# A change to a kernel

A Trainium2 kernel in Tile. Each change is traced through the code before it is run; then its result is given, and at the end why.

## The inputs

From the reference program:

~~~python
D_MODEL = 1024
BATCH = 1
SEQ = 256
DEPTH = 2
N_MIXERS = 2
ROPE_THETA = 500000.0
ROT_DIM = 16
Q_BLOCK = 128
NORM_EPS = 1e-6
NEG_INF = -1e30
DA_HEAD_DIM = 64
DA_V_DIM = 2 * DA_HEAD_DIM
DA_HEADS = D_MODEL // DA_V_DIM
NSA_HEAD_DIM = 64
NSA_HEADS = D_MODEL // NSA_HEAD_DIM
NSA_KV_GROUPS = 2
NSA_HEADS_PER_GROUP = NSA_HEADS // NSA_KV_GROUPS
NSA_CMP_BLOCK = 32
NSA_CMP_STRIDE = 16
NSA_CMP_HIDDEN = 4 * NSA_HEAD_DIM
NSA_SEL_BLOCK = 64
NSA_TOP_N = 16
NSA_WINDOW = 512
NSA_FORCE = 1e4
NSA_IN_DIM = NSA_HEADS * NSA_HEAD_DIM + 6 * NSA_KV_GROUPS * NSA_HEAD_DIM + 3 * NSA_HEADS
MOE_GROUPS = 4
MOE_EXPERTS_PER_GROUP = 8
MOE_EXPERTS = MOE_GROUPS * MOE_EXPERTS_PER_GROUP
MOE_TOP_K = 2
MOE_HIDDEN = D_MODEL // 4
N_MEM = 256
MLSTM_HEADS = 4
MLSTM_HEAD_DIM = D_MODEL // 16
MLSTM_WIDTH = MLSTM_HEADS * MLSTM_HEAD_DIM
MLSTM_CHUNK = 64
MLSTM_CONV = 4
CONF_CHANNELS = D_MODEL // 4
CONF_KERNEL = 31
FOX_HEADS = 8
FOX_HEAD_DIM = D_MODEL // 16
FOX_BLOCK = 128
def setup_inputs(seed=0):
    out = dict(first_inputs(seed))
    for name, value in second_inputs(seed + 1).items():
        if name != "x":
            out[name + "_2"] = value
    return out
def setup_inputs(seed=0):
    import zlib
    import numpy as np
    out = dict(_drawn_inputs(seed))
    spreads = {}
    factors = {'nsa_cmp_pos': 4.171,
     'nsa_cmp_b1': 8.0,
     'moe_b_group': 4.867,
     'moe_b_expert': 2.715,
     'mlstm_conv_b_2': 3.1,
     'mlstm_b_i_2': 64.0,
     'conf_ln_w_2': 3.873,
     'conf_ln_b_2': 2.941,
     'norm_xattn_w_2': 4.175,
     'norm_mem_w_2': 3.564,
     'norm_final_w_2': 8.416,
     'norm_ffn_w_2': 3.726}
    for name, (base, spread) in spreads.items():
        noise = np.random.default_rng([zlib.crc32(name.encode()), seed]).standard_normal(out[name].shape)
        drawn = base * np.exp(spread * noise) if base else spread * noise
        out[name] = __import__('jax').numpy.asarray(drawn.astype(out[name].dtype))
    for name, factor in factors.items():
        out[name] = (out[name] * factor).astype(out[name].dtype)
    return out
~~~

## The kernel

This version passes the check below. Parts that the changes do not touch are left out, as marked.

~~~python
import math
from contextlib import ExitStack
import concourse.bass as bass
import concourse.tile as tile
from concourse import mybir
from concourse.bass import ds
import concourse._compat as _compat
def _warn_once_fixed(msg, *args, **kwargs):
    kwargs.pop("level", None)
_compat.warn_once_per_call_stack = _warn_once_fixed
_compat.log.warn_once_per_call_stack = _warn_once_fixed
try:
# ... lines 13 to 22 left out
OP = mybir.AluOpType
AX = mybir.AxisListType
PSUM = bass.MemoryType.PSUM
NEG = -1e30
CAP = 64
# ... lines 28 to 62 left out
class Kernel:
# ... lines 64 to 70 left out
        if key is not None and key in self.ready:
# ... lines 72 to 89 left out
    def cols(self, w, c0, n):
        return self.get(8, n, [(None, w.rearrange("(p j) n -> p j n", j=8)[:, :, c0:c0 + n])])
    def rows(self, w, c, n=2):
        return self.get(n, w.shape[1], [(None, w[c * 128:(c + n) * 128, :].rearrange("(j p) n -> p j n", p=128))])
    def pieces(self, specs):
        for key, a, b, srcs, perm in specs:
            src = self.get(a, b, srcs, key=key)
            h = max(1, 1024 // b)
            for i in range(0, a, h):
# ... lines 99 to 103 left out
                if perm:
                    for c in range(2):
                        pv = lambda z: z.rearrange("p j (c h d) -> p j c h d", c=2, h=2)[:, :, c]
                        sv = s.rearrange("p j (h c d) -> p j h c d", c=2, h=2)[:, :, :, c]
                        self.nc.scalar.activation(pv(hi), sv, AF.Copy)
                        eng.tensor_tensor(out=pv(lo), in0=sv, in1=pv(hi).bitcast(F32), op=OP.subtract)
                else:
                    self.nc.scalar.activation(hi, s, AF.Copy)
# ... lines 112 to 114 left out
                    if m:
                        self.nc.gpsimd.tensor_tensor(out=fl[:, h * b - m:], in0=fs[:, h * b - m:],
                                                     in1=fh[:, h * b - m:], op=OP.subtract)
                    if m < h * b:
                        self.nc.vector.tensor_tensor(out=fl[:, :h * b - m], in0=fs[:, :h * b - m],
                                                     in1=fh[:, :h * b - m], op=OP.subtract)
# ... lines 121 to 139 left out
    def cspec(self, key, w, c0, n=256, perm=False):
        return key, 8, n, [(None, w.rearrange("(p j) n -> p j n", j=8)[:, :, c0:c0 + n])], perm
    def rspec(self, key, w, c, n=2):
        return key, n, w.shape[1], [(None, w[c * 128:(c + n) * 128, :].rearrange("(j p) n -> p j n", p=128))], False
    def mm3(self, out, l, r, start, stop):
        mm = self.nc.tensor.matmul
        mm(out, l[0], r[0], start=start, stop=False, skip_group_check=True)
        mm(out, l[0], r[1], start=False, stop=False, skip_group_check=True)
        mm(out, l[1], r[0], start=False, stop=stop, skip_group_check=True)
    def split_act(self, hi, lo, src):
        self.nc.scalar.activation(hi, src, AF.Copy)
        self.nc.vector.tensor_tensor(out=lo, in0=src, in1=hi.bitcast(F32), op=OP.subtract)
    def setup(self):
# ... lines 153 to 184 left out
        V = nc.vector
        self.ident = c.tile([128, 128], F32, name="ident")
        V.tensor_scalar(self.ident, jp, 0.0, None, op0=OP.is_equal)
        self.identb = c.tile([128, 128], BF, name="identb")
        V.tensor_copy(self.identb, self.ident)
        self.cmask = c.tile([128, 128], BF, name="cmask")
        V.tensor_scalar(self.cmask, jp, 0.0, NEG, op0=OP.is_gt, op1=OP.mult)
        self.before = c.tile([128, 128], BF, name="before")
        V.tensor_scalar(self.before, jp, 0.0, None, op0=OP.is_gt)
        self.tri = c.tile([128, 256], F32, name="tri")
        V.memset(self.tri, 1.0)
        V.tensor_scalar(self.tri[:, 0:128], jp, 0.0, None, op0=OP.is_ge)
# ... lines 197 to 231 left out
        V.tensor_copy(self.cb, ca[:, :, None].to_broadcast([128, 8, 32]))
        self.pidx = pidx
    def rope_tables(self, psum, P):
        nc, c, V, A = self.nc, self.const, self.nc.vector, self.A
# ... lines 236 to 250 left out
        V.tensor_scalar(ang, pos, freq, None, op0=OP.mult)
# ... lines 252 to 254 left out
        V.tensor_scalar(n, n, big, None, op0=OP.subtract)
# ... lines 256 to 267 left out
        V.tensor_tensor(out=a2, in0=a2, in1=ang, op=OP.max)
# ... lines 269 to 272 left out
        for o in (0, 64):
            V.tensor_scalar(self.swap[:, o:o + 8], self.ident[:, o + 8:o + 16], -1.0, None, op0=OP.mult)
            V.tensor_copy(self.swap[:, o + 8:o + 16], self.ident[:, o:o + 8])
    def rope(self, dst, src, n, ps):
        nc, V = self.nc, self.nc.vector
        nc.tensor.matmul(ps, self.swap, src, start=True, stop=True)
        cb = self.cosT[:, None, :].to_broadcast([128, n, 256])
        sb = self.sinT[:, None, :].to_broadcast([128, n, 256])
        V.tensor_tensor(out=dst, in0=src, in1=cb, op=OP.mult)
        V.tensor_tensor(out=src, in0=ps, in1=sb, op=OP.mult)
        V.tensor_tensor(out=dst, in0=dst, in1=src, op=OP.add)
    def ada(self, l, s, bcast=None, slack=False):
        nc, V = self.nc, self.nc.vector
# ... lines 286 to 303 left out
        nc.scalar.activation(m, ps, AF.Copy)
# ... lines 305 to 313 left out
        else:
            for b in range(2):
# ... lines 316 to 321 left out
                nc.scalar.activation(bcast[:, b * 512:(b + 1) * 512], ps, AF.Copy)
# ... lines 323 to 327 left out
        V = self.nc.vector
# ... lines 329 to 346 left out
    def diag(self, r, d=None):
        d = d or self.tmp.tile([128, 2, 128], F32, name="diag", tag="diag", bufs=1)
        for t in range(2):
            self.nc.vector.tensor_scalar(d[:, t], self.ident, r[:, t:t + 1], None, op0=OP.mult)
# ... lines 351 to 366 left out
    def scaled_hl(self, hi, lo, ps, scale):
        self.nc.scalar.activation(hi, ps, AF.Copy, scale=scale)
        self.nc.vector.scalar_tensor_tensor(lo, ps, scale, hi.bitcast(F32), op0=OP.mult, op1=OP.subtract)
    def norm_T(self, banks, hl, scale, bias=None, d=None):
        nc, V = self.nc, self.nc.vector
        d = d or self.diag(self.rstd())
        for j in range(8):
# ... lines 374 to 383 left out
            else:
                nc.scalar.activation(z, ps, AF.Identity, scale=sj, bias=bias[:, j:j + 1])
                nc.scalar.activation(hi, z, AF.Copy)
            V.tensor_tensor(out=lo, in0=z, in1=hi.bitcast(F32), op=OP.subtract)
    def norm_f(self, banks, f, r, scale, bias=None):
        nc, V = self.nc, self.nc.vector
# ... lines 390 to 452 left out
        V = self.nc.vector
# ... lines 454 to 467 left out
        nc, V = self.nc, self.nc.vector
        V.tensor_reduce(nmx, ps, axis=AX.X, op=OP.max, negate=True)
# ... lines 470 to 474 left out
    def add_mask(self, s):
        self.nc.tensor.matmul(s[:, 0:384].rearrange("p (b k) -> p b k", k=128)[:, 0::2, :], self.identb,
                              self.cmask[:, None, :].to_broadcast([128, 2, 128]), start=False, stop=True,
                              skip_group_check=True)
    def causal_softmax(self, s, pool, bufs=2):
        nc, V = self.nc, self.nc.vector
# ... lines 481 to 483 left out
        for qt in range(2):
# ... lines 485 to 494 left out
    def transposed(self, ps, pool, a0, a1, bufs=2):
        nc = self.nc
        pt = ps.tile([128, 512], F32, name="pt", tag="pt", bufs=bufs)[:, 0:384].rearrange("p (a b) -> p a b", a=3)
        nc.tensor.transpose(pt[:, 0], a0, self.ident)
        for kt in range(2):
            nc.tensor.transpose(pt[:, 1 + kt], a1[:, kt * 128:(kt + 1) * 128], self.ident)
        aT = pool.tile([128, 3, 128], F32, name="aT", tag="aT", bufs=4)
        nc.scalar.activation(aT, pt, AF.Copy)
        return aT
    def diff(self, g1):
        nc, V, A, tc = self.nc, self.nc.vector, self.A, self.tc
# ... lines 506 to 508 left out
        with ExitStack() as ph:
# ... lines 510 to 520 left out
            with ExitStack() as ph1:
# ... lines 522 to 539 left out
                def raws(p, scale):
                    raw = P1.tile([128, 2, 256], F32, name="raw", tag="raw", bufs=2)
                    nc.scalar.activation(raw, p, AF.Copy, scale=scale)
                    return raw
                def roped(key, raw):
                    d = P1.tile([128, 2, 256], F32, name="qk", tag="qk", bufs=4)
                    self.rope(d, raw, 2, mm())
                    QK[key] = d
                def proj(u):
# ... lines 549 to 559 left out
                    nc.scalar.activation(v, p, AF.Copy)
# ... lines 561 to 563 left out
                def qk(h):
# ... lines 565 to 568 left out
                    for qt in range(2):
                        for cc in range(2):
                            r = slice(64 * cc, 64 * cc + 64)
                            nc.tensor.matmul(s[:, cc, 128 * qt:128 + 256 * qt], q[r, hh, qt * 128:(qt + 1) * 128],
                                             k[r, hh, :128 * (qt + 1)], start=qt == 0, stop=False,
                                             skip_group_check=True)
# ... lines 575 to 582 left out
                def tr(h):
                    aw = S.pop(h)
                    pt = ps.tile([128, 3, 128], F32, name="pt", tag="pt", bufs=1)
                    nc.tensor.transpose(pt[:, 0], aw[0], self.ident)
                    for kt in range(2):
                        nc.tensor.transpose(pt[:, 1 + kt], aw[1][:, kt * 128:(kt + 1) * 128], self.ident)
                    aT = P1.tile([128, 3, 128], F32, name="aT", tag="aT", bufs=2)
                    nc.scalar.activation(aT, pt, AF.Copy)
# ... lines 591 to 601 left out
                def norm(u):
# ... lines 603 to 608 left out
                    o = P.tile([128, 4, 128], F32, name="on", tag="on", bufs=2)
                    V.tensor_tensor(out=o, in0=po, in1=r[:, :, None].to_broadcast([128, 4, 128]), op=OP.mult)
                    on[u] = o
                def post(u, p):
                    for q in range(2):
                        for t in range(2):
                            nc.tensor.transpose(p[:, q, t * 128:(t + 1) * 128], on[u][:, 2 * q + t], self.ident)
# ... lines 616 to 626 left out
                V.tensor_tensor(out=nlam, in0=ls[:, 1:2], in1=ls[:, 0:1], op=OP.subtract)
                V.tensor_scalar(nlam, nlam, lam_init, None, op0=OP.subtract)
# ... lines 629 to 677 left out
    def route_prep(self, n, scale, shift, pb):
        V = self.nc.vector
        if shift is not None:
            for j in range(8):
                self.nc.tensor.matmul(pb[:, 0:n], shift[:, j:j + 1].to_broadcast([128, 128]), self.rw[:, j, 0:n],
# ... lines 683 to 685 left out
        V.tensor_tensor(out=rw, in0=rw, in1=scale[:, :, None].to_broadcast([128, 8, n]), op=OP.mult)
    def route_rows(self, n, xT, banks, pl, fill=None):
        self.pl = pl.rearrange("p (t n) -> p t n", t=2)
        def after(t):
# ... lines 690 to 692 left out
            for g in range(2):
                for j in range(4):
                    self.nc.tensor.transpose(pts[g][:, j], self.x[:, t, 4 * g + j::8], self.ident)
            for g in range(2):
                if t and g == 0:
                    self.nc.vector.tensor_copy(xT[:, t, 0:4], pts[g])
                else:
                    self.nc.scalar.activation(xT[:, t, 4 * g:4 * g + 4], pts[g], AF.Copy)
# ... lines 701 to 709 left out
        V, pl = self.nc.vector, self.pl
# ... lines 711 to 724 left out
        V = self.nc.vector
        V.tensor_scalar(self.rsc, self.modT[:, 6 * l + 4], 1.0, None, op0=OP.add)
        V.tensor_tensor(out=self.rsc, in0=self.rsc, in1=self.normT[:, 2 * l + 1], op=OP.mult)
        self.route_prep(36, self.rsc, self.modT[:, 6 * l + 3], pb)
    def rank_slots(self, P, ps, sel, selb, n, between):
        nc, V = self.nc, self.nc.vector
# ... lines 731 to 737 left out
        V.scalar_tensor_tensor(slot, rk, 1.0, sel, op0=OP.add, op1=OP.mult)
# ... lines 739 to 741 left out
        nc, V = self.nc, self.nc.vector
        over = P.tile([128, 2, n], F32, name="over")
        V.tensor_scalar(over, slot, float(cap), None, op0=OP.is_ge)
# ... lines 745 to 750 left out
    def normed_rows(self, P, xnh, xnl, tiles=(0, 1)):
        nc = self.nc
        for t in range(2):
            r = self.rr[:, t:t + 1]
            nc.scalar.activation(xnh[:, t], self.x[:, t], AF.Copy, scale=r)
            if t in tiles:
                xf = P.tile([128, 1024], F32, name="xf", bufs=len(tiles))
                nc.scalar.activation(xf, self.x[:, t], AF.Copy, scale=r)
                nc.gpsimd.tensor_tensor(out=xnl[:, t], in0=xf, in1=xnh[:, t].bitcast(F32), op=OP.subtract)
    def top2(self, P, le, n, iota):
        V = self.nc.vector
# ... lines 762 to 766 left out
        for i in range(2):
# ... lines 768 to 773 left out
            if i == 0:
                V.tensor_tensor(out=d, in0=m8[:, :, 1], in1=m8[:, :, 0], op=OP.subtract)
# ... lines 776 to 778 left out
        self.nc.scalar.activation(P.tile([128, 1], F32, name="warm"), self.zero, AF.Silu)
        return oh, e
    def chosen(self, P, oh, n):
        V = self.nc.vector
        sel = P.tile([128, 2, n], F32, name="sel")
        V.tensor_tensor(out=sel, in0=oh[0], in1=oh[1], op=OP.add)
# ... lines 785 to 788 left out
        V = self.nc.vector
        w0 = P.tile([128, 2], F32, name="w0")
        w1 = P.tile([128, 2], F32, name="w1")
        V.tensor_scalar(w0, e, 1.0, None, op0=OP.add)
# ... lines 793 to 795 left out
        V.tensor_tensor(out=w1, in0=w0, in1=e, op=OP.mult)
# ... lines 797 to 801 left out
    def general(self, ov, n, hT, scale, shift, combo, wg, wu, wd, ff, gate):
        nc, V, tc = self.nc, self.nc.vector, self.tc
        nch = ff // 256
        with ExitStack() as ph:
# ... lines 806 to 808 left out
            with tc.If(flag > 0):
                self.norm_f(self.banks(ps, *[("gT", 1)] * 8), hT, self.rr, scale, shift)
                with tc.For_i(0, n, 1) as e:
                    fe = nc.values_load(ov[0:1, ds(e, 1)], min_val=0, max_val=1)
                    with tc.If(fe > 0):
                        acc = [[ps.tile([128, 512], F32, name=f"gacc{t}{h}") for h in range(2)] for t in range(2)]
                        for c in range(nch):
                            pt = ps.tile([128, 2, 256], F32, name="gpt")
                            for t in range(2):
# ... lines 818 to 829 left out
                                for q in range(2):
                                    nc.tensor.transpose(pt[:, q, t * 128:(t + 1) * 128], sg[:, q::2], self.ident)
                            aT = P.tile([128, 2, 256], F32, name="gaT")
                            nc.scalar.activation(aT, pt, AF.Copy)
# ... lines 834 to 858 left out
    def moe(self, l, g2, more, mid=None, late=None):
        nc, V, A, tc = self.nc, self.nc.vector, self.A, self.tc
        wg, wu, wd = A["moe_w_gate"][l], A["moe_w_up"][l], A["moe_w_down"][l]
        with ExitStack() as ph:
# ... lines 863 to 872 left out
            def onehot(o):
                t_ = PO.tile([128, 2, 4, CAP], F32R, name="oho", tag="oho", bufs=2)
                for t in range(2):
                    V.tensor_tensor(out=t_[:, t], in0=self.iota[:, None, 0:CAP].to_broadcast([128, 4, CAP]),
                                    in1=slot[:, t, 4 * o:4 * o + 4, None].to_broadcast([128, 4, CAP]), op=OP.is_equal)
# ... lines 878 to 892 left out
            def prep(p, pt):
                o, q = divmod(p, 2)
                oh = OHS[o][:, :, q * 128:(q + 1) * 128].bitcast(F32)
                for t in range(2):
                    nc.tensor.transpose(pt[:, t * 128:(t + 1) * 128], oh[:, t], self.ident)
# ... lines 898 to 953 left out
            def gate_up(p):
# ... lines 955 to 957 left out
                for i, nm in enumerate("gu"):
                    for j in range(8):
                        for ex in range(2):
                            c0 = (2 * q + ex) * CAP
                            nc.tensor.matmul(pgu[64 * ex:64 * ex + 64, i], HT[o][:, j, c0:c0 + CAP],
# ... lines 963 to 969 left out
            def tr(p):
                sg = AT[p]
                pt = ps.tile([128, 2, 256], F32, name="pat", tag="y0")
                for q in range(2):
                    nc.tensor.transpose(pt[:, q, 0:128], sg[:, q::2], self.ident)
                aT = P.tile([128, 2, 128], F32, name="aT", tag="maT", bufs=2)
                nc.scalar.activation(aT, pt[:, :, 0:128], AF.Copy)
                AT[p] = aT
            YY = {}
            def down(p):
# ... lines 980 to 990 left out
                for h in range(2):
                    nc.scalar.activation(yh[:, h], y[h], AF.Copy)
                    V.tensor_tensor(out=yl[:, h], in0=y[h], in1=yh[:, h].bitcast(F32), op=OP.subtract)
# ... lines 994 to 1035 left out
    def nsa(self, g1, more_ctx, more):
        nc, V, A, ada = self.nc, self.nc.vector, self.A, self.ada_fill
        w_in, w_out = A["nsa_w_in"][0], A["nsa_w_out"][0]
        w_in3 = w_in.rearrange("(p j) n -> p j n", j=8)
        def two(key, c0, c1, perm=False):
            return key, 8, 256, [(lambda z: z[:, :, 0:128], w_in3[:, :, c0:c0 + 128]),
# ... lines 1042 to 1048 left out
        with ExitStack() as ph:
# ... lines 1050 to 1076 left out
            def raws(p, scale=1.0):
                raw = P1.tile([128, 2, 256], F32, name="raw", tag="raw")
                nc.scalar.activation(raw, p, AF.Copy, scale=scale)
                return raw
            def roped(d, raw):
                self.rope(d, raw, 2, mm())
            def proj(i):
                p = mm()
                yield from self.features(("q", i), p, hT)
                raw = raws(p, 0.125)
                yield
                d = P1.tile([128, 2, 256], F32, name="q", tag="q", bufs=3)
                roped(d, raw)
# ... lines 1090 to 1093 left out
            def cmp_attn(B):
                for g in range(2):
# ... lines 1096 to 1104 left out
                    V.tensor_tensor(out=pcx, in0=sv[:, :, 0], in1=cm[:, :, None, :].to_broadcast([128, 2, 4, 32]),
# ... lines 1106 to 1108 left out
                    V.tensor_tensor(out=pcf, in0=pcf, in1=mx[:, :, None].to_broadcast([128, 8, 32]), op=OP.subtract)
# ... lines 1110 to 1115 left out
                    V.tensor_tensor(out=m4, in0=m4, in1=rv[:, :, None].to_broadcast([128, 2, 4]), op=OP.mult)
                    V.tensor_tensor(out=pcf, in0=pcf, in1=mx[:, :, None].to_broadcast([128, 8, 32]), op=OP.mult)
                    PC[B, g] = pcx
                    yield
                for g in range(2):
                    pt = mm()
                    for t in range(2):
                        nc.tensor.transpose(pt[:, 0, t * 128:(t + 1) * 128],
                                            PC[B, g][:, t].rearrange("p c n -> p (c n)"), self.ident)
                    pcT = P1.tile([128, 256], F32, name="pcT", tag=f"pcT{g}", bufs=1)
                    nc.scalar.activation(pcT, pt[:, 0], AF.Copy)
                    PC[B, g] = pcT
                    yield
            with ExitStack() as pa:
# ... lines 1130 to 1135 left out
                nc.scalar.activation(kcv, p, AF.Copy)
                idr = PA.tile([128, 2, 2, 64], F32, name="idr")
                for r in range(2):
                    V.tensor_copy(idr[:, :, r], self.ident.rearrange("p (g d) -> p g d", g=2))
                sel = PA.tile([128, 2, 32], F32, name="sel")
                i4 = self.ident.rearrange("p (v h q) -> p v h q", v=2, h=2)
                V.tensor_tensor(out=sel, in0=i4[:, :, 0], in1=i4[:, :, 1], op=OP.add)
                blk = PA.tile([128, 4], F32, name="blk")
                V.tensor_reduce(blk, self.ident.rearrange("p (c n) -> p c n", n=32), axis=AX.X, op=OP.add)
                p = mm()
                nc.tensor.transpose(p[:, 0, 0:32], posr, self.ident[0:32, 0:32])
# ... lines 1147 to 1152 left out
                for v in range(2):
# ... lines 1154 to 1157 left out
                    for i in range(2):
                        ab[v, i] = PA.tile([128, 8, 34], F32, name=f"ab{v}{i}")
                        V.memset(ab[v, i][:, :, 32:34], 0.0)
                        for par in range(2):
                            r = slice(64 * par, 64 * par + 64)
                            src = pr[r].rearrange("p g (m r q) -> p r (g m) q", q=2, r=8)[:, :, :, par]
                            V.tensor_tensor(out=ab[v, i][r, :, 0:32], in0=src,
                                            in1=posT[r, v, i, :, None].to_broadcast([64, 8, 32]), op=OP.add)
                drain(ks)
                raw = raws(p)
# ... lines 1168 to 1170 left out
                roped(ksw, raw)
                drain(vs)
                nc.scalar.activation(vsw, p, AF.Copy)
# ... lines 1174 to 1187 left out
                nc.scalar.activation(part, hid, AF.Copy)
# ... lines 1189 to 1199 left out
                nc.scalar.activation(gr, pg[:, 0], AF.Copy)
# ... lines 1201 to 1208 left out
                for i, tb in enumerate((self.cosT, self.sinT)):
                    for t in range(2):
                        nc.tensor.transpose(p[:, t, 8 * i:8 * i + 8], tb[0:8, t * 128:(t + 1) * 128],
                                            self.ident[0:8, 0:8])
# ... lines 1213 to 1215 left out
                co = cs[:, :, 0, None, :].to_broadcast([128, 2, 4, 8])
                si = cs[:, :, 1, None, :].to_broadcast([128, 2, 4, 8])
# ... lines 1218 to 1220 left out
                V.tensor_tensor(out=a1, in0=r4[0], in1=r4[1], op=OP.subtract)
                V.tensor_tensor(out=a2, in0=r4[2], in1=r4[3], op=OP.add)
                p = ps.tile([128, 2, 256], F32, name="pgt", tag="pt", bufs=2)
                for t in range(2):
                    nc.tensor.transpose(p[:, t, 0:128], gr[:, t * 128:(t + 1) * 128], self.ident)
# ... lines 1226 to 1228 left out
                for ch in range(2):
                    nc.tensor.transpose(pt[:, 0, ch * 64:ch * 64 + 64], hs[:, ch * 128:(ch + 1) * 128],
                                        self.ident[0:64, 0:64])
# ... lines 1232 to 1237 left out
                for ch in range(2):
                    V.tensor_copy(hv[:, ch, :, :, 0:16], pv_[:, ch, 1, :, None, :].to_broadcast([128, 2, 4, 16]))
# ... lines 1240 to 1253 left out
                for g in range(2):
                    V.tensor_tensor(out=vb[:, g], in0=pc[:, g, None, 0:64].to_broadcast([128, 4, 64]),
                                    in1=blk[:, :, None].to_broadcast([128, 4, 64]), op=OP.mult)
# ... lines 1257 to 1260 left out
            def qk(n):
# ... lines 1262 to 1264 left out
                for qt in range(2):
                    for g in range(2):
                        r = slice(64 * g, 64 * g + 64)
                        nc.tensor.matmul(s[:, g, 128 * qt:128 + 256 * qt], Q[c][r, qt * 128:(qt + 1) * 128],
                                         ksw[r, i, :128 * (qt + 1)], start=qt == 0, stop=False, skip_group_check=True)
# ... lines 1270 to 1348 left out
    def mem_prep(self, l, bank):
        nc, V = self.nc, self.nc.vector
        m, d = self.memd
        for i in range(4):
# ... lines 1353 to 1357 left out
            for q in range(2):
# ... lines 1359 to 1361 left out
                else:
                    nc.scalar.activation(self.mT[:, j], pt[:, q], AF.Copy, scale=self.nmemT[:, l, j:j + 1])
            yield
    def mem_kv(self, l, c, bank):
# ... lines 1366 to 1378 left out
        if c < 2:
            nc.scalar.activation(self.mk[:, 2 * c:2 * c + 2], p, AF.Copy)
        else:
            nc.scalar.activation(self.mv[:, :, (c - 2) * 256:(c - 1) * 256], p, AF.Copy)
        yield
    def xattn(self, l):
        nc, V, A = self.nc, self.nc.vector, self.A
        w_q, w_o = A["xattn_w_q_2"][l], A["xattn_w_o_2"][l]
        with ExitStack() as ph:
# ... lines 1388 to 1403 left out
            def proj(u):
# ... lines 1405 to 1407 left out
                nc.scalar.activation(q, p, AF.Copy)
# ... lines 1409 to 1424 left out
            def tr(h):
                p = S.pop(h)
                pt = ps.tile([128, 2, 256], F32, name="pt", tag="pt", bufs=2)
                for mt in range(2):
                    for qt in range(2):
                        nc.tensor.transpose(pt[:, mt, qt * 128:(qt + 1) * 128], p[:, qt, mt * 128:(mt + 1) * 128],
                                            self.ident)
                AT[h] = P.tile([128, 2, 256], F32, name="pT")
                nc.scalar.activation(AT[h], pt, AF.Copy)
# ... lines 1434 to 1441 left out
            fill = Filler(proj(0), proj(1), *([self.mem_prep(1, lambda: mm().rearrange("p a b -> p (a b)"))]
                                              if l == 0 else []))
            for n in range(6):
                if n < 4:
                    fill.need(lambda: n in Q)
                    att(n)
                fill.step(1 + n // 2)
                if n >= 2:
                    pv(n - 2)
                fill.step(n // 2)
                if 1 <= n <= 4:
                    tr(n - 1)
                if n == 4:
                    acc = [[mm().rearrange("p a b -> p (a b)") for _ in range(2)],
                           [ps.tile([128, 512], F32, name="acc", tag="s", bufs=2) for _ in range(2)]]
                    o = self.out_proj("o", 4, oT, acc)
                if n >= 4:
                    next(o)
            drain(o)
            if l == 0:
                kv = self.mem_kv(1, 0, lambda: next(self.banks(ps, ("pt", 2))))
                for _ in range(4):
                    next(kv)
                self.add_x(acc)
                drain(kv)
                return
            self.route_prep(8, self.nffnT[:, 1], None, None)
            xT = P.tile([128, 2, 8, 128], F32, name="xT", bufs=1)
            bk = self.banks(ps, ("pt", 2), ("pt", 2), ("mm", 3), ("mm", 3))
            pl = ps.tile([128, 512], F32, name="pl", tag="po", bufs=1)
            self.add_x(acc, after=self.route_rows(8, xT, bk, pl))
            self.route_logits(8, xT, False)
            self.prime()
            for z in self.moe2_specs()[2:2 + len(self.slots)]:
                self.ahead(*z[:4])
    def ffn(self):
        nc, V, A = self.nc, self.nc.vector, self.A
        wg, wu, wd = A["ffn_w_gate_2"][0], A["ffn_w_up_2"][0], A["ffn_w_down_2"][0]
        n = wg.shape[1] // 256
        with ExitStack() as ph:
            specs = []
            for i in range(n + 1):
                if i < n:
                    specs += [self.cspec(("g", i), wg, i * 256), self.cspec(("u", i), wu, i * 256)]
                if i:
                    specs.append(self.rspec(("d", i - 1), wd, 2 * (i - 1)))
            self.feed(ph, specs, 4)
            P = self.pool("ffn", 2, ctx=ph)
            hT = (P.tile([128, 8, 256], F32R, name="hTh", bufs=1), P.tile([128, 8, 256], F32R, name="hTl", bufs=1))
            ps = self.pool("ffnps", psum=True, ctx=ph)
            self.norm_T(self.banks(ps, *[(f"acc{t}{h}", 1) for t in range(2) for h in range(2)], *[("gu", 4)] * 4),
                        hT, self.nffnT[:, 0])
            acc = [[ps.tile([128, 512], F32, name=f"acc{t}{h}") for h in range(2)] for t in range(2)]
            AT = {}
            def down(i):
                aT = AT.pop(i)
                w = [self.piece(("d", i))[0] for _ in range(2)]
                for t in range(2):
                    for h in range(2):
                        for q in range(2):
                            self.mm3(acc[t][h], tuple(z[:, q, t * 128:(t + 1) * 128] for z in aT),
                                     tuple(z[:, h * 512:(h + 1) * 512] for z in w[q]), i + q == 0,
                                     i == n - 1 and q == 1)
            for i in range(n):
                pp = []
                for nm in "gu":
                    p = ps.tile([128, 2, 256], F32, name="pgu", tag="gu", bufs=4)
                    drain(self.features((nm, i), p, hT))
                    pp.append(p)
                sg = P.tile([128, 2, 256], F32, name="sg")
                nc.scalar.activation(sg, pp[0], AF.Silu)
                V.tensor_tensor(out=sg, in0=pp[1], in1=sg, op=OP.mult)
                AT[i] = (P.tile([128, 2, 256], F32R, name="ah"), P.tile([128, 2, 256], F32R, name="al"))
                self.split_act(AT[i][0], AT[i][1], sg)
                if i >= 1:
                    down(i - 1)
            down(n - 1)
            kv = self.mem_kv(1, 1, lambda: next(self.banks(ps, ("gu", 4))))
            for _ in range(4):
                next(kv)
# ... lines 1522 to 1531 stand in the diff
                       ("conf_ln_w_2", 2), ("conf_ln_b_2", 2), ("mlstm_norm_w_2", 2)):
            src = A[key][l]
            pat = "(c p) -> c p" if len(src.shape) == 1 else "k (c p) -> (k c) p"
            nc.gpsimd.dma_start(self.mrows[r0:r0 + n], src.rearrange(pat, p=128))
            r0 += n
        for key, n in (("mlstm_b_i_2", 4), ("mlstm_b_f_2", 4), ("fox_b_f_2", 8)):
            b = A[key]
            nc.gpsimd.dma_start(self.mbias[:, c0:c0 + n],
                                bass.AP(tensor=b.tensor, offset=b.offset + l * n, ap=[[0, 128], [1, n]]))
            c0 += n
    def mixer(self, l, first=None):
        nc, V, A = self.nc, self.nc.vector, self.A
        w_in, w_out = A["w_in_2"][l], A["w_out_2"][l]
        w_in3 = w_in.rearrange("(p j) n -> p j n", j=8)
        with ExitStack() as ph:
            specs = [self.cspec(("glu", i), w_in, 1032 + i * 256) for i in (1, 0)]
            specs.append(("gates", 8, 128, [(lambda z: z[:, :, 0:64], w_in3[:, :, 968:1032]),
                                            (lambda z: z[:, :, 64:128], w_in3[:, :, 3024:3088])], False))
            specs += [self.cspec(("qk", i), w_in, i * 256) for i in range(2)]
            specs += [self.cspec(("mvo", i), w_in, 512 + i * 256) for i in range(2)]
            for i in range(2):
                specs += [self.cspec(("fq", i, k), w_in, 1544 + 512 * k + 256 * i) for k in range(2)]
                specs.append(self.cspec(("fv", i), w_in, 2568 + 256 * i))
            specs += [self.rspec(("o", c // 2), w_out, c) for c in range(0, 8, 2)]
            if l:
                self.feed(ph, specs, 4)
            ps = self.pool("mixps", psum=True, ctx=ph)
            P = self.pool("mix", ctx=ph)
            cat = self.alloc_hl(P, [128, 8, 256], "cat")
            hT = self.alloc_hl(P, [128, 8, 256], "hT")
            cv = P.tile([128, 90], F32, name="cv")
            rows, bias = self.mrows, self.mbias
            def mm():
                return ps.tile([128, 2, 256], F32, name="mm", tag="mm", bufs=3)
            def bank():
                return mm().rearrange("p a b -> p (a b)")
            def scores():
                return ps.tile([128, 2, 512], F32, name="s", tag="s", bufs=1)
            def col(base, stride=1):
# ... lines 1571 to 1577 stand in the diff
            mvo, fv = (g.rearrange("p (t n) -> p t n", t=2) for g in self.gb)
            u = P.tile([128, 2, 286], F32, name="u")
            hc = P.tile([128, 2, 256], F32, name="hc")
            num = P.tile([128, 2, 4, 64], F32, name="num")
            den = P.tile([128, 2, 4], F32, name="den")
            D = set()
            if l == 0:
                for _ in self.banks(ps, ("pt", 2), ("pt", 2), ("s", 1)):
                    pass
                drain(self.mem_prep(0, bank))
                first()
                kv = self.mem_kv(0, 0, bank)
                for _ in range(4):
                    next(kv)
                self.feed(ph, specs, 4)
            bk = self.banks(ps, *[("pt", 2)] * 2, ("po", 1), ("s", 1), *[("mm", 3)] * 2, *[("pt", 2)] * 2)
            self.norm_T(bk, hT, self.nmixT[:, l])
            if l == 0:
                drain(kv)
            def glu():
                V.memset(u[:, :, 0:30], 0.0)
                for i in (1, 0):
                    p = mm()
                    yield from self.features(("glu", i), p, hT)
                    if i == 1:
                        nc.scalar.activation(u[:, :, 30:286], p, AF.Sigmoid)
                        yield
                V.tensor_tensor(out=u[:, :, 30:286], in0=p, in1=u[:, :, 30:286], op=OP.mult)
            def conv_glu():
                for q in range(2):
                    V.tensor_scalar(hc[:, q], u[:, q, 0:256], ccw(q, 0), ccb(q), op0=OP.mult, op1=OP.add)
                for k in range(1, 31):
                    for q in range(2):
                        V.scalar_tensor_tensor(hc[:, q], u[:, q, k:k + 256], ccw(q, k), hc[:, q], op0=OP.mult,
                                               op1=OP.add)
# ... lines 1613 to 1620 stand in the diff
                p = mm()
                for t in range(2):
                    nc.tensor.transpose(p[:, t, 0:128], gT[:, t * 128:(t + 1) * 128], self.ident)
                G = P.tile([128, 2, 16], F32, name="G")
                for i in range(2):
# ... lines 1626 to 1651 stand in the diff
                nc.tensor.matmul(pc[:, 1, 0:4], self.tri[:, 0:128], nl[:, 1, 0:4], start=False, stop=True)
                nM = P.tile([128, 2, 4], F32, name="nM")
                V.tensor_copy(eM, pc[:, :, 0:4])
                yield
                for a in range(2):
                    s = scores()
                    for i in range(2):
                        self.add_u(s[:, i], 2 * a + i, True)
                        self.add_mask(s[:, i])
                    for qt in range(2):
                        sq = s[:, :, 128 * qt:128 + 256 * qt]
                        m = nM[:, qt, 2 * a:2 * a + 2]
                        V.tensor_reduce(m, sq, axis=AX.X, op=OP.max)
                        V.tensor_scalar(m, m, 0.0, -1.0, op0=OP.max, op1=OP.mult)
                        for i in range(2):
                            nc.scalar.activation(Wm[:, 2 * a + i, 128 * qt:128 + 256 * qt], sq[:, i], AF.Exp,
                                                 bias=m[:, i:i + 1])
                    yield
                V.tensor_tensor(out=eM, in0=eM, in1=nM, op=OP.add)
                nc.scalar.activation(eM, eM, AF.Exp)
            def conv_qk():
                for i in range(2):
                    p = mm()
                    yield from self.features(("qk", i), p, hT)
                    for q in range(2):
                        c = 2 * i + q
                        x, y = p[:, q], mqk[:, c]
                        V.tensor_scalar(y, x, mcw(c, 3), mcb(c), op0=OP.mult, op1=OP.add)
                        for k in range(3):
                            d = 3 - k
                            V.scalar_tensor_tensor(y[:, d:], x[:, :256 - d], mcw(c, k), y[:, d:], op0=OP.mult,
                                                   op1=OP.add)
                    yield
                nc.scalar.activation(mqk, mqk, AF.Silu)
            def rows_proj(key, i, dst, act=AF.Copy):
                p = mm()
                yield from self.tokens((key, i), p, hT)
                nc.scalar.activation(dst[:, :, i * 256:(i + 1) * 256], p, act)
                D.add((key, i))
                yield
            FQ, S, AT, PO = {}, {}, {}, {}
            def fox_proj(i):
                for k in range(2):
                    p = mm()
                    yield from self.features(("fq", i, k), p, hT)
                    d = P.tile([128, 2, 256], F32, name="fqk", tag="fqk", bufs=4)
                    nc.scalar.activation(d, p, AF.Copy, scale=1.0 if k else 0.125)
                    FQ[i, k] = d
                    yield
            def qk(n):
                if n < 2:
                    s = scores()
                    for qt in range(2):
                        for i in range(2):
                            r = slice(64 * i, 64 * i + 64)
                            nc.tensor.matmul(s[:, i, 128 * qt:128 + 256 * qt], mqk[r, n, qt * 128:(qt + 1) * 128],
                                             mqk[r, 2 + n, :128 * (qt + 1)], start=True, stop=True)
                    aw = []
                    for i in range(2):
                        w = P.tile([128, 2, 256], F32, name="S", tag="p", bufs=4).rearrange("p a b -> p (a b)")
                        for qt in range(2):
                            z = slice(128 * qt, 128 + 256 * qt)
                            V.scalar_tensor_tensor(w[:, z], s[:, i, z], 0.125, Wm[:, 2 * n + i, z], op0=OP.mult,
                                                   op1=OP.mult, accum_out=den[:, qt, 2 * n + i:2 * n + i + 1])
                        aw.append((w[:, 0:128], w[:, 128:384]))
                    S[n] = aw
                    return
                c = n - 2
                fill.need(lambda: (c // 2, 1) in FQ)
                q, k = FQ[c // 2, 0][:, c % 2], FQ[c // 2, 1][:, c % 2]
                s = scores()
                for qt in range(2):
                    for i in range(2):
                        r = slice(64 * i, 64 * i + 64)
                        nc.tensor.matmul(s[:, i, 128 * qt:128 + 256 * qt], q[r, qt * 128:(qt + 1) * 128],
                                         k[r, :128 * (qt + 1)], start=qt == 0, stop=False, skip_group_check=True)
                for i in range(2):
                    self.add_u(s[:, i], 4 + 2 * c + i, False)
                aw = self.causal_softmax(s, P, 4)
                for qt in range(2):
# ... lines 1732 to 1737 left out
            def pv(n):
                aT = AT.pop(n)
                if n < 2:
# ... lines 1741 to 1746 left out
                    nc.scalar.activation(num[:, :, 2 * n:2 * n + 2], po, AF.Copy)
# ... lines 1748 to 1758 left out
            def mlstm_end():
# ... lines 1760 to 1766 left out
                V.tensor_tensor(out=nv, in0=nv, in1=r[:, :, None].to_broadcast([128, 8, 64]), op=OP.mult)
                sq = P.tile([128, 8, 64], F32, name="msq", tag="raw")
# ... lines 1769 to 1772 left out
                V.tensor_tensor(out=nv, in0=nv, in1=r[:, :, None].to_broadcast([128, 8, 64]), op=OP.mult)
# ... lines 1774 to 1777 left out
                for c in range(2):
                    for t in range(2):
                        nc.tensor.transpose(p[:, c, t * 128:(t + 1) * 128], nr[:, t, c * 128:(c + 1) * 128], self.ident)
# ... lines 1781 to 1783 left out
            def conf_end():
                p = mm()
                for c in range(2):
                    for t in range(2):
                        nc.tensor.transpose(p[:, t, c * 128:(c + 1) * 128], hc[:, c, t * 128:(t + 1) * 128], self.ident)
# ... lines 1789 to 1797 left out
                cr = P.tile([128, 2, 256], F32, name="cr", tag="raw")
                for t in range(2):
                    V.tensor_scalar(cr[:, t], p[:, t], ag[:, t, 0:1], r[:, t:t + 1], op0=OP.subtract, op1=OP.mult)
                yield
                p = mm()
                for c in range(2):
                    for t in range(2):
                        nc.tensor.transpose(p[:, c, t * 128:(t + 1) * 128], cr[:, t, c * 128:(c + 1) * 128], self.ident)
                d = P.tile([128, 2, 256], F32, name="cd", tag="raw")
# ... lines 1807 to 1811 left out
            nc.tensor.transpose(pr[:, 0, 0:90], rows[0:90], self.ident[0:90, 0:90])
# ... lines 1813 to 1817 left out
            fill = Filler(conv_qk(), *[rows_proj("mvo", i, mvo, AF.Sigmoid if i else AF.Copy) for i in range(2)],
# ... lines 1819 to 1858 left out
    def moe2_specs(self):
# ... lines 1860 to 1862 left out
        def down(e, th):
            c0, n = TH[th]
            for k in range(n // 256):
                yield (("d", e, th, k), 2, 1024,
                       [(None, A["moe_w_down_2"][0, e, c0:c0 + n].rearrange("(p j) d -> p j d", j=n // 128)
                         [:, 2 * k:2 * k + 2])], False)
        for i, (e, th) in enumerate(stages):
            c0, n = TH[th]
            for nm, w in (("g", A["moe_w_gate_2"]), ("u", A["moe_w_up_2"])):
                specs += [((nm, e, th, k), 2, n,
                           [(None, w[0, e].rearrange("(p j) n -> p j n", j=8)[:, 2 * k:2 * k + 2, c0:c0 + n])], False)
# ... lines 1874 to 1877 left out
    def moe2(self, temp, gain):
        nc, V, A = self.nc, self.nc.vector, self.A
        wg, wu, wd = A["moe_w_gate_2"][0], A["moe_w_up_2"][0], A["moe_w_down_2"][0]
        TH, stages = self.moe2_stages()
        with ExitStack() as ph:
# ... lines 1883 to 1885 left out
            def onehot(o):
                t_ = PO.tile([128, 2, 2, CAP2], F32R, name="oho", tag="oho", bufs=2)
                for t in range(2):
                    V.tensor_tensor(out=t_[:, t], in0=self.iota[:, None, 0:CAP2].to_broadcast([128, 2, CAP2]),
                                    in1=slot[:, t, 2 * o:2 * o + 2, None].to_broadcast([128, 2, CAP2]),
# ... lines 1891 to 1910 left out
            def prep(e, pt):
                o, q = divmod(e, 2)
                oh = OHS[o][:, :, q * 128:(q + 1) * 128].bitcast(F32)
                for t in range(2):
                    nc.tensor.transpose(pt[:, t * 128:(t + 1) * 128], oh[:, t], self.ident)
# ... lines 1916 to 1923 left out
            with ExitStack() as ph1:
# ... lines 1925 to 1931 left out
                V.scalar_tensor_tensor(xnl[:, 1], self.x[:, 1], self.rr[:, 1:2], xnh[:, 1].bitcast(F32), op0=OP.mult,
                                       op1=OP.subtract)
# ... lines 1934 to 1945 left out
            def gu(e, th, nm, fill):
                c0, n = TH[th]
# ... lines 1948 to 1960 left out
            def act(e, th, pg, pu):
                n = TH[th][1]
                a = P.tile([128, 1024], F32, name="act", tag="act")
                for b in range(2):
# ... lines 1965 to 1967 left out
                    V.scalar_tensor_tensor(ab, pu[:, b, 0:m], ST[e][1], ab, op0=OP.mult, op1=OP.mult)
                AT[e, th] = a
            def tr(e, th):
# ... lines 1971 to 1975 left out
                for j0 in range(0, nj, 4):
                    m = min(4, nj - j0)
                    pt = ps.tile([128, 4, 128], F32, name="pat", tag="misc", bufs=2)
                    for j in range(m):
                        nc.tensor.transpose(pt[:, j], a[:, j0 + j:n:nj], self.ident)
                    hi, lo = aT[0][:, j0:j0 + m], aT[1][:, j0:j0 + m]
                    nc.scalar.activation(hi, pt[:, 0:m], AF.Copy)
                    V.tensor_tensor(out=lo, in0=pt[:, 0:m], in1=hi.bitcast(F32), op=OP.subtract)
# ... lines 1984 to 1986 left out
            def down(e, th):
# ... lines 1988 to 2007 left out
                for h in range(2):
# ... lines 2009 to 2011 left out
                    nc.scalar.activation(hl[0][:, h], yy[h], AF.Copy)
                    V.tensor_tensor(out=hl[1][:, h], in0=yy[h], in1=hl[0][:, h].bitcast(F32), op=OP.subtract)
# ... lines 2014 to 2031 left out
            for i, (e, th) in enumerate(stages):
# ... lines 2033 to 2042 left out
                pu = gu(e, th, "u", fill)
                fill.drain()
                act(e, th, pg, pu)
# ... lines 2046 to 2053 left out
        V = self.nc.vector
# ... lines 2055 to 2058 left out
def program(ctx, tc, A, out):
# ... lines 2060 to 2137 left out
    for t in range(2):
        lo, hi = k.x[:, t, 0:512], k.x[:, t, 512:1024]
        nc.scalar.activation(lo, lo, AF.Copy, scale=r[:, t:t + 1])
# ... lines 2141 to 2168 left out
~~~

## The check

Each version is built for the chip and then run in the instruction-level simulator with its race detector on. The run must end, and the outputs must be finite and agree with the reference within bounds. A version can fail by a data race, a semaphore race, a deadlock, NaN or inf, wrong values, a read of memory that it has not written, or a refusal by the build. The simulator fills memory that was never written with NaN and refuses most reads of bytes that still belong to an earlier tile. Tile gives a tile its slot at its first write; tiles of one tag take their slots in the order in which the code first writes them, while other ready work may be reordered; a deadlock over slots is found when the kernel is built.

## Change 1, to the kernel above

~~~diff
--- before.py
+++ after.py
@@ -1522,10 +1522,8 @@
             self.add_x(acc)
             drain(kv)
     def add_u(self, s, h, start):
-        w = self.ident[:, h:h + 1].to_broadcast([128, 128])
-        for qt in range(2):
-            self.nc.tensor.matmul(s[:, 128 * qt:128 + 256 * qt], w, self.uT[:, :128 * (qt + 1)],
-                                  start=start and qt == 0, stop=False, skip_group_check=True)
+        self.nc.tensor.matmul(s[:, 0:384], self.uw[:, h:h + 1].to_broadcast([44, 128]), self.uT, start=start, stop=False,
+                              skip_group_check=True)
     def mixer_load(self, l):
         nc, A, r0, c0 = self.nc, self.A, 0, 0
         for key, n in (("mlstm_conv_w_2", 16), ("mlstm_conv_b_2", 4), ("conf_conv_w_2", 62), ("conf_conv_b_2", 2),
@@ -1571,7 +1569,9 @@
                 return lambda c, k=0: cv[:, base + stride * k + c:base + stride * k + c + 1]
             mcw, mcb, ccw = col(0, 4), col(16), col(20, 2)
             ccb, lnw, lnb, mnw = col(82), col(84), col(86), col(88)
-            uT = self.uT = P.tile([128, 256], F32, name="uT")
+            uT = self.uT = P.tile([44, 384], F32R, name="uT")
+            uw = self.uw = P.tile([44, 12], F32R, name="uw")
+            V.tensor_tensor(out=uw, in0=self.ident[0:44, 0:12], in1=self.ident[0:44, 32:44], op=OP.add)
             eM = P.tile([128, 2, 4], F32, name="eM")
             Wm = P.tile([128, 4, 384], F32, name="Wm")
             mqk = P.tile([128, 4, 256], F32, name="mqk")
@@ -1613,8 +1613,12 @@
                     if k % 2 == 0:
                         yield
             def gates():
+                nw = P.tile([128, 2, 44], F32, name="nl")
+                ip = P.tile([128, 2, 44], F32, name="ip")
                 p = mm()
                 drain(self.features("gates", p, hT, n=1))
+                V.memset(nw, 0.0)
+                V.memset(ip, 0.0)
                 gT = P.tile([128, 256], F32, name="gT")
                 nc.scalar.activation(gT, p[:, 0], AF.Copy)
                 yield
@@ -1626,26 +1630,28 @@
                     V.tensor_tensor(out=G[:, :, 8 * i:8 * i + 8], in0=p[:, :, 56 + 64 * i:64 + 64 * i],
                                     in1=bias[:, None, 8 * i:8 * i + 8].to_broadcast([128, 2, 8]), op=OP.add)
                 f = G[:, :, 4:16]
-                nl = P.tile([128, 2, 12], F32, name="nl")
+                nl = nw[:, :, 0:12]
                 e = P.tile([128, 2, 12], F32, name="ge")
                 V.tensor_scalar(nl, f, -1.0, None, op0=OP.mult)
                 V.tensor_tensor(out=e, in0=nl, in1=f, op=OP.max)
                 nc.scalar.activation(e, e, AF.Exp, scale=-1.0)
                 nc.scalar.activation(e, e, AF.Ln, bias=1.0)
                 V.scalar_tensor_tensor(nl, nl, 0.0, e, op0=OP.max, op1=OP.add)
-                ip = P.tile([128, 2, 12], F32, name="ip")
-                V.memset(ip, 0.0)
-                V.tensor_copy(ip[:, :, 0:4], G[:, :, 0:4])
-                V.memset(uT, 0.0)
+                V.tensor_copy(nw[:, :, 32:44], nl)
+                for i in range(2):
+                    V.tensor_copy(ip[:, :, 32 * i:32 * i + 4], G[:, :, 0:4])
                 yield
                 yield
                 p = mm()
-                pu = p[0:12, 0]
-                nc.tensor.matmul(pu, nl[:, 0], self.tri, start=True, stop=False)
-                nc.tensor.matmul(pu[:, 128:256], nl[:, 1], self.tri[:, 0:128], start=False, stop=False)
+                pu = p[0:44, 0]
+                nc.tensor.matmul(pu, nw[:, 0], self.tri, start=True, stop=False)
+                nc.tensor.matmul(pu[:, 128:256], nw[:, 1], self.tri[:, 0:128], start=False, stop=False)
                 for t in range(2):
                     nc.tensor.matmul(pu[:, t * 128:(t + 1) * 128], ip[:, t], self.ident, start=False, stop=t == 1)
-                V.tensor_copy(uT[0:12], pu)
+                for c0, n in ((0, 128), (128, 256)):
+                    nc.scalar.activation(uT[:, c0:c0 + n], pu[:, 0:n], AF.Copy)
+                    V.tensor_tensor(out=uT[32:44, c0:c0 + n], in0=pu[32:44, 0:n],
+                                    in1=uT[32:44, c0:c0 + n].bitcast(F32), op=OP.subtract)
                 pc = mm()
                 nc.tensor.matmul(pc[:, 0, 0:4], self.tri[:, 0:128], nl[:, 0, 0:4], start=True, stop=True)
                 nc.tensor.matmul(pc[:, 1, 0:4], self.ones, nl[:, 0, 0:4], start=True, stop=False)
~~~

### Trace

1. Hunks in order.
   - `add_u`: two F32 matmuls with K=128 become one F32R matmul into `s[:, 0:384]`, with K=44, stationary `self.uw[:, h:h+1]` and moving `self.uT`.
   - Tiles: `uT` goes from [128,256] F32 to [44,384] F32R. `uw` [44,12] F32R is new and is filled by one VectorE add of two `ident` slices.
   - `gates` start: `nw` (name "nl") and `ip` become [128,2,44], with memsets placed after the features.
   - `gates` body: `nl` is a view of `nw`. Copies fill columns 32:44 of `nw` and 0:4 and 32:36 of `ip`. `pu` becomes `p[0:44, 0]`. `uT` is filled in two column ranges by ScalarE and VectorE, and its memset is gone.

2. `uw`: row r, column h is `ident[r,h] + ident[r,32+h]`. For h=0 the ones are at rows 0 and 32; for h=5 at 5 and 37; for h=11 at 11 and 43. Rows 12 to 31 are zero. Both SBUF inputs start at partition 0, so they share a quadrant, and 1.0 survives F32R rounding. The write precedes `gates` and `qk` in the code.

3. Does every column of `nw` and `ip` have a writer before the matmuls? `V.memset(nw, 0.0)` and `V.memset(ip, 0.0)` cover 44 columns for both t. `nl` then writes 0:12, and `V.tensor_copy(nw[:, :, 32:44], nl)` follows the last update of `nl`. The loop over i writes `ip` columns 0:4 and 32:36 from `G[:, :, 0:4]`. Columns 12:32 remain zero. `pc` still reads `nl[:, 0, 0:4]`, which is inside the view. These reads are initialised.

4. `pu` accumulation: `nw[:, 0]` is [128,44] against `tri` [128,256], giving [44,256] with start=True. The second matmul adds 128 columns at 128:256, and the two `ip` matmuls add 0:128 and 128:256. All use K=128 and the same 44 output partitions, within one bank (`p` is 2 × 256 × 4 = 2048 bytes). Rows 32:44 repeat rows 0:12. The group is sound.

5. `uT` fill: the trip (0,128) writes columns 0:128 from `pu[:,0:128]`; the trip (128,256) writes columns 128:384 from `pu[:,0:256]`. ScalarE writes all 44 rows rounded. VectorE then writes rows 32:44 as `pu - hi`, reading hi in place elementwise. It has one PSUM input and one SBUF input, both starting at partition 32. So rows 0:12 are hi, 12:32 zero, 32:44 lo, and the removed memset is not missed.
   The second ScalarE read and the first VectorE read touch the same bank of `p`; Tile orders two engines on one bank of a tensor. No unordered access arises here.

6. Does the single matmul supply the right columns? Query tile 0 uses `s[:,0:128]` and keys 0:128, which is `uT[:,0:128]`. Query tile 1 uses `s[:,128:384]` and keys 0:256, which is `uT[:,128:384]`. The value is hi[h]+lo[h], each times 1.0. The residual is a rounding of lo only, so precision stays near fp32. With `start=True` in `gates` the matmul clears its own bank; in fox, `start=False` adds to `qk`. The values are right if the adds execute in order. 384 columns fit one bank, since `s[:, i]` is 512 fp32.

7. Space: per partition `uT` grows 512 bytes, `nw` and `ip` 256 each, and `uw` adds 48 before padding. The total of the pools cannot be formed; the growth is about 1.1 KiB.

8. Slots: "nl" and "ip" are each requested once per run of `gates`, and the `mm` request order is unchanged. The moved memsets precede every reader and wait for nothing later. No cycle appears.

9. What changed for TensorE neighbours? The old `add_u` contracted over 128 partitions and so occupied every row group. The new one contracts over 44 partitions starting at 0, which needs row groups 0 and 1 only: a 64-row tile at row 0. In `gates` its neighbour in the bank is `add_mask`, with `identb` over K=128, which shares those rows. That path has no disjoint row tiles.

10. The fox path differs. `qk` has `r = slice(64 * i, 64 * i + 64)` and writes `s[:, i, ...]`. For i=0 the tile is rows 0:64 into the first bank; for i=1 it is rows 64:128 into the second. The issue order for c=0 is (qt0,i0), (qt0,i1), (qt1,i0), (qt1,i1), then `add_u(s[:, 0], 4, False)`, then `add_u(s[:, 1], 5, False)`.
    The last call writes the second bank from rows 0:64, while (qt1,i1) writes that bank from rows 64:128. Both cover partitions 0:128 and columns 128:384.

11. Is anything between those two writes a guard? The Trainium skill's PSUM page says that different row tiles may not access one bank at the same time, that the chip does not restrict this, and that a collision is an error or a silently wrong sum. Tile gives two TensorE instructions queue order only, which it states is not enough across row tiles. No semaphore and no other engine stands between them, and `add_mask` comes only later.

12. Can `add_u(s[:,0])` act as the spacer? It uses rows 0:64 and the first bank, so it can overlap (qt1,i1) on rows 64:128. It streams 384 columns of F32R. The F32 product of (qt1,i1) streams 256 columns at a rate that the Trainium skill does not give for F32. The skill's tensor engine page does state that matmuls start and end in program order, yet packed tiles overlap about 4 ns apart. Overlap of the last `add_u` with (qt1,i1) is therefore not excluded by a line of the code; only timing could separate them.

13. Did the old code meet this? Its K=128 `add_u` needed all rows, so it could not run beside either half-array tile. The removed full-height operand was what kept the second bank safe. The heads with c=1, 2 and 3 repeat the same pattern, `add_u(s[:,1], 7)`, 9 and 11, in both mixers.

14. Forecast: the arithmetic, initialisation and slots close. The one fault found is the write of `s[:, 1]` from the row tile at 0 directly after writes from the row tile at 64, in the same bank and quadrants, with only queue order. If the detector tracks row tiles, it reports a PSUM bank conflict at the first fox `qk`. If it takes TensorE queue order as sufficient, the values agree and the version passes. The conflict is the likelier first report, by a modest margin.

Verdict before the run: it fails with a data race (chance of passing: 42 in 100).

### Result

The version failed with a data race.

~~~text
PsumBankConflict: PSUM bank conflict (core 0): PE WRITE(s_9319) and the earlier PE WRITE(s_9319) both use PSUM bank 3, partitions 0-31, and nothing orders them: the earlier instruction is PE instruction #4970 and engine PE is only synchronized with PE instructions through #4864. PSUM collision: two Tensor Engine matmuls from different row tiles (stationary operands at SBUF partitions 64 and 0, tiling mode 64x128) write the same PSUM bank quadrant (partitions 0-127 and 0-127) without ordering. The PE array runs different row tiles of one tiling mode concurrently; on trn2 this is NRT error 1004 (PSUM_COLLISION) at 4 or more fp32 columns per matmul and silently wrong sums at 1-2 columns.
Prior Instruction I-9323 :  PE Matmult out=[dt.float32@s_9319_set+640:[[1024, 128], [1, 256]]] in=[dt.float32@fqk_9157_set+32768:[[512, 64], [1, 256]], dt.float32@fqk_9088_set+32896:[[512, 64], [1, 128]]] start_tensor_calc=False stop_tensor_calc=False tile_size=(64, 128) tile_position=(64, 0) 
Current Instruction I-9325 :  PE Matmult out=[dt.float32@s_9319_set+512:[[1024, 128], [1, 384]]] in=[dt.float32r@uT_8352_set:[[384, 44], [1, 384]], dt.float32r@uw_8353_set+5:[[12, 44], [0, 128]]] start_tensor_calc=False stop_tensor_calc=False tile_size=(64, 128) tile_position=(0, 0) 
~~~

## Trying a fix

Steps 10 and 11 found it: I-9325 is `add_u(s[:, 1], 5, False)`, 44 rows in tile (0, 0), and I-9323 is `qk`'s qt=1, i=1 matmul in tile (64, 0), both in bank 3. The repair must make the `add_u` operands full height.

~~~diff
--- before.py
+++ after.py
@@ -1523,5 +1523,5 @@
             drain(kv)
     def add_u(self, s, h, start):
-        self.nc.tensor.matmul(s[:, 0:384], self.uw[:, h:h + 1].to_broadcast([44, 128]), self.uT, start=start, stop=False,
+        self.nc.tensor.matmul(s[:, 0:384], self.uw[:, h:h + 1].to_broadcast([128, 128]), self.uT, start=start, stop=False,
                               skip_group_check=True)
     def mixer_load(self, l):
@@ -1570,7 +1570,7 @@
             mcw, mcb, ccw = col(0, 4), col(16), col(20, 2)
             ccb, lnw, lnb, mnw = col(82), col(84), col(86), col(88)
-            uT = self.uT = P.tile([44, 384], F32R, name="uT")
-            uw = self.uw = P.tile([44, 12], F32R, name="uw")
-            V.tensor_tensor(out=uw, in0=self.ident[0:44, 0:12], in1=self.ident[0:44, 32:44], op=OP.add)
+            uT = self.uT = P.tile([128, 384], F32R, name="uT")
+            uw = self.uw = P.tile([128, 12], F32R, name="uw")
+            V.tensor_tensor(out=uw, in0=self.ident[:, 0:12], in1=self.ident[:, 32:44], op=OP.add)
             eM = P.tile([128, 2, 4], F32, name="eM")
             Wm = P.tile([128, 4, 384], F32, name="Wm")
@@ -1639,4 +1639,6 @@
                 V.scalar_tensor_tensor(nl, nl, 0.0, e, op0=OP.max, op1=OP.add)
                 V.tensor_copy(nw[:, :, 32:44], nl)
+                for c0, n in ((0, 256), (256, 128)):
+                    V.tensor_scalar(uT[:, c0:c0 + n], self.tri[:, 0:n], 0.0, None, op0=OP.mult)
                 for i in range(2):
                     V.tensor_copy(ip[:, :, 32 * i:32 * i + 4], G[:, :, 0:4])
@@ -1650,5 +1652,5 @@
                     nc.tensor.matmul(pu[:, t * 128:(t + 1) * 128], ip[:, t], self.ident, start=False, stop=t == 1)
                 for c0, n in ((0, 128), (128, 256)):
-                    nc.scalar.activation(uT[:, c0:c0 + n], pu[:, 0:n], AF.Copy)
+                    nc.scalar.activation(uT[0:44, c0:c0 + n], pu[:, 0:n], AF.Copy)
                     V.tensor_tensor(out=uT[32:44, c0:c0 + n], in0=pu[32:44, 0:n],
                                     in1=uT[32:44, c0:c0 + n].bitcast(F32), op=OP.subtract)
~~~

With 128 contraction rows `add_u` is in no half-height row tile, as in the old kernel. Rows 44 to 127 of `uw` are zero from `ident`, and those of `uT` are zero times finite `tri`, written as F32R; rows 0 to 43 are overwritten later. Bytes per partition do not grow against the failing version. What remains is a fault hidden behind the first report: F32R precision in the split gates. It looks small. Chance of passing: 86 in 100.

The patched version passed the check.

The run confirms that full-height operands clear the report and that values hold in the simulator; the patched version was not run on a chip. The patch cures the fault and keeps the single F32R matmul. It gives up the 44-row operands and adds two zeroing writes to `uT`. The cause's "must make the `add_u` operands full height" is too strong: an enforced order between the two writes would also answer the message. `add_u` is shared, so its calls for the other fox heads are mended with it.

## Why change 1 failed

The deciding rule is in the Trainium skill's PSUM page: different row tiles may not access one PSUM bank at the same time, and software has to order them. Queue order on TensorE does not order row tiles of one tiling mode.

In the original kernel the same `qk` lines stood beside a 128-row `ident` operand, which needed every row group.

A chip is exposed: the skill page gives error 1004 at four or more columns. Whether these two overlap in time was not run.

The trace in hindsight. Steps 10 and 11 decided it. Step 11 holds on the printed lines: `qk` has no call of `add_mask` between its matmuls and the two `add_u` calls. The result settles the doubt in steps 12 and 14: the checker does not take queue order, or the intervening `add_u(s[:, 0], 4, False)`, as a guard. Step 13's repeats for 7, 9 and 11 were not reached by the failing run; the patched version ran them with full-height operands and passed. The trace named no second fault, and the run showed none.

To carry over. When a change shortens a matmul's contraction to 64 rows or fewer, moves the start partition of such a matmul, or sends it to a bank that others write, list the other matmuls that write the same PSUM bank and compare their stationary start partitions. Queue order does not separate different row tiles of one tiling mode, whereas a 128-row operand uses every row group.
